# A change to a kernel

A Trainium2 kernel in raw Bass. Each change is traced through the code before it is run; then its result is given, and at the end why.

## The inputs

From the reference program:

~~~python
D_MODEL = 1024
BATCH = 1
SEQ = 1024
DEPTH = 1
DEC_BATCH = 8
DEC_SEQ = 8
PAST_LEN = 2048
PAGE_SIZE = 128
N_HEADS = 8
N_KV_HEADS = 2
REP = N_HEADS // N_KV_HEADS
HEAD_DIM = 64
ATTN_WIDTH = N_HEADS * HEAD_DIM
KV_WIDTH = N_KV_HEADS * HEAD_DIM
WINDOW = 128
ATTN_BLOCK = WINDOW
ROT_DIM = HEAD_DIM // 4
ROPE_THETA = 500000.0
NEG_INF = -1e30
SSM_WIDTH = D_MODEL - ATTN_WIDTH
SSM_GROUP = 16
N_SSM_GROUPS = SSM_WIDTH // SSM_GROUP
SSM_STATE = 64
IN_WIDTH = ATTN_WIDTH + 2 * KV_WIDTH + SSM_WIDTH
PEER_HEADS = 8
N_KEYS = 128
N_EXPERTS = N_KEYS * N_KEYS
PEER_TOPK = 16
PEER_QDIM = 256
PEER_HALF = PEER_QDIM // 2
PEER_CHUNK = 128
RMS_EPS = 1e-5
kernel_name = 'hymba_swa_s5_peer_step'
~~~

The reference program's inputs, by name, type and shape:

~~~text
x_prompt: float32 [1, 1024, 1024]
x_sample: float32 [8, 8, 1024]
cache_k: float32 [1, 8, 128, 2, 64]
cache_v: float32 [1, 8, 128, 2, 64]
state_ssm_re: float32 [1, 8, 32, 64]
state_ssm_im: float32 [1, 8, 32, 64]
norm_mix: float32 [1, 1024]
w_in: float32 [1, 1024, 1280]
b_in: float32 [1, 1280]
attn_sinks: float32 [1, 8]
ssm_lam_re: float32 [1, 32, 64]
ssm_lam_im: float32 [1, 32, 64]
ssm_log_step: float32 [1, 32]
ssm_b_re: float32 [1, 32, 64, 16]
ssm_b_im: float32 [1, 32, 64, 16]
ssm_c_re: float32 [1, 32, 16, 64]
ssm_c_im: float32 [1, 32, 16, 64]
ssm_d: float32 [1, 512]
ssm_w_glu: float32 [1, 512, 512]
ssm_b_glu: float32 [1, 512]
norm_attn_out: float32 [1, 512]
norm_ssm_out: float32 [1, 512]
w_out: float32 [1, 1024, 1024]
norm_ffn: float32 [1, 1024]
peer_w_query: float32 [1, 1024, 2048]
peer_sub_keys: float32 [1, 8, 2, 128, 128]
peer_u: float32 [1, 16384, 1024]
peer_v: float32 [1, 16384, 1024]
norm_final: float32 [1024]
~~~

## The kernel

This version passes the check below. Parts that the changes do not touch are left out, as marked.

~~~python
from contextlib import ExitStack
import concourse.bass as bass
import numpy as np
from concourse import mybir
F32 = mybir.dt.float32
U32 = mybir.dt.uint32
ALU = mybir.AluOpType
ACT = mybir.ActivationFunctionType
AX = mybir.AxisListType
P = 128
D = 1024
KD = D // P
SEQ, NB, DEC = 1024, 8, 8
NS_ROWS = NB * DEC
PT = SEQ // P
ROWS_PAD = (PT + 1) * P
assert 2 * NS_ROWS == P
PAST = 2048
HEADS, KV, REP, HD = 8, 2, 4, 64
AW = HEADS * HD
W = 128
ROT = HD // 4
HALF = ROT // 2
SW = D - AW
GRP, CH, ST = 32, 16, 64
assert PT % 2 == 0
# ... lines 27 to 30 left out
IN_W = AW + 2 * KV * HD + SW
U_COL = AW + 2 * KV * HD
EH, KEYS, TOPK, QH = 8, 128, 16, 128
EPS = 1e-5
NEG = float(np.float32(-1e30))
SCALE = HD ** -0.5
TWO_PI = 2 * np.pi
# ... lines 38 to 41 left out
class Count:
    def __init__(self, sem, step=1):
        self.sem, self.step = sem, step
        self.first = 2 if step == 1 else 1
    def prime(self, eng):
        assert self.step == 1
        eng.sem_inc(self.sem, 1)
    def mark(self, ins):
        ins.then_inc(self.sem, 16 if self.step >= 16 else 1)
    def of(self, eng, t):
        if isinstance(t, int) and t + self.first <= 0:
            return
        eng.wait_ge(self.sem, (t + self.first) * self.step)
    def held(self, eng, t):
        self.of(eng, t)
        eng.nop(nofuse=True)
class Steps:
    def __init__(self, sem):
        self.sem, self.n = sem, 0
    def mark(self, ins):
        self.n += 1
        ins.then_inc(self.sem, 1)
        return self.n
    def chain(self, eng, ins):
        self.mark(ins)
        eng.wait_ge(self.sem, self.n)
# ... lines 68 to 70 left out
    def sb(self, name, shape, dt=F32):
        return self.ctx.enter_context(self.nc.sbuf_tensor(name, shape, dt))
# ... lines 73 to 81 left out
def bcast(ap, n, dim):
    shape = list(ap.shape)
    return ap.unsqueeze(dim).to_broadcast(shape[:dim] + [n] + shape[dim:])
def mix_tokens(nc, sems, a, s, shared, par):
    with ExitStack() as ctx:
        c = Core(nc, ctx, sems)
        w_in = c.sb("w_in", [P, KD, IN_W])
        w_top, g_attn, ident, half = shared.w_top, shared.g_attn, shared.ident, shared.half
        b_in = c.sb("b_in", [P, IN_W])
        g_mix = c.sb("g_mix", [P, KD])
        sink = c.sb("sink", [P, HEADS])
# ... lines 93 to 96 left out
        xs = c.sb("xs", [P, D])
        xT = c.sb("xT", [P, KD, P])
        pj = c.sb("pj", [P, 2, IN_W])
        rt = c.sb("rt", [P, 4, HEADS + KV, HALF])
        qT = c.sb("qT", [P, REP, P])
        kT = c.sb("kT", [P, 2, P])
        vb = c.sb("vb", [P, 2, P])
# ... lines 104 to 121 stand in the diff
        zeroed = c.sem("zeroed_a")
        x_in = [c.sem("x_in_even"), c.sem("x_in_odd")]
        tables_in, xk_in = c.count("tables_in", 32), c.count("xk_in", 16)
# ... lines 125 to 133 stand in the diff
        def x_is_in(eng, t, p):
            eng.wait_ge(x_in[p], (t - p + 2) * 8)
        def steps(eng, step):
            step(0, 0, first=True)
            with eng.Fori(0, PT // 2 - 1) as i:
                step(i * 2 + 1, 1)
                step(i * 2 + 2, 0)
            step(PT - 1, 1, last=True)
        with nc.Block() as block:
            @block.sync
            def _(sp):
                def load_x(t, p):
                    k["xs_done"].held(sp, t - 2)
                    sp.dma_start(xt[:, p, :], a["x"][bass.ts(t, P), :]).then_inc(x_in[p], 16)
                def load_tables(t, p):
                    k["maxed"].held(sp, t - 2)
                    tables_in.held(sp, t - 1)
                    tables_in.mark(sp.dma_start(rope[:, p, :], a["rope"][bass.ts(t, P), :]))
                    tables_in.mark(sp.dma_start(mask[:, p, :], a["mask"][bass.ts(t, P), :]))
                def load_residual(t, p):
                    xk_in.held(sp, t - 1)
                    xk_in.mark(sp.dma_start(xk[:, p, :], a["x"][bass.ts(t, P), :]))
                def store_x1(t, p):
                    k["x1_done"].held(sp, t)
                    x1_out.mark(sp.dma_start(s["x1"][bass.ts(t, P), :], xk[:, p, :]))
                def store_u(t, p):
                    k["pj_done"].held(sp, t)
                    u_out.held(sp, t - 1)
                    u_out.mark(sp.dma_start(s["u"][bass.ts(t, P), :], pj[:, p, U_COL:]))
                def step(t, p, first=False, last=False):
# ... lines 164 to 166 left out
                    if not first:
                        store_x1(t - 1, 1 - p)
                        x1_out.held(sp, t - 1)
# ... lines 170 to 174 left out
                sp.dma_start(ident[:], a["ident"]).then_inc(weights, 16)
                sp.dma_start(g_mix[:], a["g_mix"]).then_inc(weights, 16)
                sp.dma_start(half[:], a["minus_half"]).then_inc(weights, 16)
                sp.dma_start(b_in[:], a["b_in"].to_broadcast([P, IN_W])).then_inc(weights, 16)
                w_rows = a["w_in"].rearrange("(k p) n -> p k n", p=P)
                for b in (2, 0, 1):
                    lo, hi = W_COLS[b]
                    sp.dma_start(w_in[:, :, lo:hi], w_rows[:, :, lo:hi]).then_inc(w_in_in[b], 16)
                    if b == 2:
                        par.load(sp, a)
# ... lines 185 to 191 stand in the diff
                sp.dma_start(shared.vc[:], a["cache_v"].rearrange("b j n -> j b n")).then_inc(shared.caches_in, 16)
                sp.dma_start(shared.mask_s[:], a["mask_s"]).then_inc(shared.caches_in, 16)
                sp.dma_start(shared.sink_s[:], a["sink_s"]).then_inc(shared.caches_in, 16)
                steps(sp, step)
                k["roped"].held(sp, PT)
                sp.dma_start(a["new_k_prompt"], pj[:, 1, AW:AW + KV * HD]).then_inc(kept, 16)
                sp.dma_start(a["new_v_prompt"], pj[:, 1, AW + KV * HD:U_COL]).then_inc(kept, 16)
                sp.dma_start(s["pj"], pj[0:NS_ROWS, 0, 0:U_COL]).then_inc(kept, 16)
                store_x1(PT - 1, 1)
                sp.wait_ge(kept, 16 * 3)
                x1_out.held(sp, PT - 1)
# ... lines 203 to 209 stand in the diff
                    mid.mark(pool.tensor_scalar(ms, src, 1.0 / width, EPS, ALU.mult, ALU.add))
                    mid.held(pool, t)
                    done.mark(pool.tensor_tensor(out, ms, half[:], ALU.pow))
                def rstd_x(t):
# ... lines 214 to 220 stand in the diff
                    cos = bcast(rope[:, p, 0:HALF], HEADS + KV, 1)
                    sin = bcast(rope[:, p, HALF:], HEADS + KV, 1)
                    tables_in.held(pool, t)
                    k["pj_done"].held(pool, t)
                    k["roped"].held(pool, t - 1)
                    pool.tensor_tensor(rt[:, 0], x1, cos, ALU.mult)
                    pool.tensor_tensor(rt[:, 1], x2, sin, ALU.mult)
                    pool.tensor_tensor(rt[:, 2], x2, cos, ALU.mult)
                    k["rope_mul"].mark(pool.tensor_tensor(rt[:, 3], x1, sin, ALU.mult))
                    k["rope_mul"].held(pool, t)
# ... lines 231 to 243 stand in the diff
                rstd_x(0)
                rstd_x(1)
                rotate(0, 0)
                steps(pool, step)
# ... lines 248 to 265 stand in the diff
                    k["p_turned"].of(act, t - 1)
                    k["den_done"].of(act, t - 1)
                    for h in range(HEADS):
                        nc.scalar.activation(pr[:, h, :], sc[:, h, :], ACT.Exp, bias=nm[:, h:h + 1],
                                             accum_out=rs[:, h:h + 1])
                    k["probs_done"].mark(nc.scalar.activation(es, sd, ACT.Exp))
                    if not last:
                        squares(t + 2, p)
                    k["p_turned"].of(act, t)
                    k["weighed"].of(act, t - 1)
                    nc.scalar.activation(ptr[:, 0:4, :].rearrange("p a n -> p (a n)"), SCf[:, 0:512], ACT.Copy)
                    k["ptr_act"].mark(nc.scalar.activation(
                        ptr[:, 4:8, :].rearrange("p a n -> p (a n)"), SCf[:, 512:1024], ACT.Copy))
                squares(0, 0)
# ... lines 280 to 289 stand in the diff
                    k["ssx_done"].of(dve, t)
                    x_is_in(dve, t, p)
                    k["xs_done"].mark(nc.vector.tensor_scalar(xs[:], xt[:, p, :], rsx, None, ALU.mult))
                def take_columns(t):
                    k["x_turned"].of(dve, t)
                    k["projected"].of(dve, t - 1)
                    for b in range(2):
                        ins = nc.vector.tensor_tensor(
                            xT[:, 4 * b:4 * b + 4, :], PJ[:, b, :].rearrange("p (k n) -> p k n", n=P),
                            bcast(g_mix[:, 4 * b:4 * b + 4], P, 2), ALU.mult)
                    k["xT_done"].mark(ins)
                def take_projection(t, p):
                    k["projected"].of(dve, t)
                    u_out.of(dve, t - 2)
                    k["v_kept"].of(dve, t - 2)
# ... lines 305 to 346 stand in the diff
                    for h in range(HEADS):
                        ins = nc.vector.tensor_tensor_reduce(
                            sc[:, h, :], SC[:, h // 2, h % 2, :], mask[:, p, :], SCALE, sink[:, h:h + 1],
                            ALU.add, ALU.max, mx[:, h:h + 1])
                    k["maxed"].mark(ins)
                    k["maxed"].of(dve, t)
                    nc.vector.tensor_scalar(nm, mx, -1.0, None, ALU.mult)
                    k["shifted"].mark(nc.vector.tensor_tensor(sd, sink[:], mx, ALU.subtract))
# ... lines 355 to 364 stand in the diff
                        par.input_matrices(nc, dve)
                    take_projection(t + 1, 1 - p)
                    k["p_turned"].of(dve, t)
                    k["weighed"].of(dve, t - 1)
                    nc.vector.tensor_copy(ptr[:, 8:12, :].rearrange("p a n -> p (a n)"), SCf[:, 1024:1536])
                    k["ptr_dve"].mark(nc.vector.tensor_copy(
                        ptr[:, 12:16, :].rearrange("p a n -> p (a n)"), SCf[:, 1536:2048]))
                dve.wait_ge(weights, 16 * N_W)
                normalise(0, 0)
                take_columns(0)
                par.on_vector(nc, dve)
# ... lines 376 to 388 stand in the diff
                    k["pj_done"].of(pe, t - 1)
                    for j in range(KD):
                        ins = nc.tensor.transpose(PJ[:, j // 4, (j % 4) * P:(j % 4 + 1) * P],
                                                  xs[:, j * P:(j + 1) * P], ident[:])
                    k["x_turned"].mark(ins)
                def project(t):
                    k["xT_done"].of(pe, t)
                    for b in (2, 0, 1):
                        lo, hi = W_COLS[b]
                        if isinstance(t, int) and t == 0:
                            pe.wait_ge(w_in_in[b], 16)
                        if b == 0:
                            k["x1_done"].of(pe, t - 2)
                        for j in range(KD):
# ... lines 403 to 413 stand in the diff
                        for j in range(AW // P):
                            ins = nc.tensor.matmul(PJ[:, b, :], aT[:, j, :], w_top[:, j, 512 * b:512 * b + 512],
                                                   start=(j == 0), stop=(j == AW // P - 1))
                    k["mixed"].mark(ins)
                def step(t, p, first=False, last=False):
                    k["roped"].of(pe, t)
                    k["ptr_act"].of(pe, t - 1)
                    k["ptr_dve"].of(pe, t - 1)
                    for r in range(REP):
                        nc.tensor.transpose(QK[:, r * P:(r + 1) * P], pj[:, p, r * P:(r + 1) * P], ident[:])
                    k["qk_turned"].mark(nc.tensor.transpose(
# ... lines 425 to 433 stand in the diff
                                               start=True, stop=True)
                    k["scored"].mark(ins)
                    if not first:
# ... lines 437 to 443 stand in the diff
                            n = 2 * h + w
                            ins = nc.tensor.transpose(SCf[:, n * P:(n + 1) * P], pr[:, h, w * W:(w + 1) * W], ident[:])
                    k["p_turned"].mark(ins)
# ... lines 447 to 465 stand in the diff
    def __init__(self, core, phase):
        self.core, self.phase, self.sems = core, phase, {}
    def __getitem__(self, name):
        if name not in self.sems:
            self.sems[name] = self.core.sem(f"{self.phase}_{name}")
        return self.sems[name]
def mix_samples(nc, sems, a, s, shared):
    with ExitStack() as ctx:
        c = Core(nc, ctx, sems)
        w_top, g_attn, ident, half = shared.w_top, shared.g_attn, shared.ident, shared.half
        R, NK = NS_ROWS, W + DEC
        qkv = c.sb("qkv_s", [R, U_COL])
        kc, vc, mask, sink = shared.kc, shared.vc, shared.mask_s, shared.sink_s
        xr = c.sb("xr_s", [R, D])
        vn = c.sb("vn", [DEC, NB, P])
        qT = c.sb("qT_s", [P, NB, REP, DEC])
        kT = c.sb("kT_s", [P, NB, NK])
        sc = c.sb("sc_s", [P, 4, NK])
        pr = c.sb("pr_s", [P, 4, NK])
        ptb = c.sb("ptb", [P, 4, P])
        ptn = c.sb("ptn", [DEC, 4, P])
        small = c.sb("small_s", [P, 8, 4])
        stat = c.sb("stat_s", [P, 4])
        oS = c.sb("o_s", [P, 4, HD])
        at = c.sb("at_s", [R, AW])
        at2 = c.sb("at2_s", [R, AW])
        aT = c.sb("aT_s", [P, AW // P, R])
        mx, nm, sd, es, rs, den, rden = (small[:, i, :] for i in range(7))
        ss, ms, rstd = (stat[0:R, i:i + 1] for i in range(3))
        TR = c.ps("TR", [P, 512])
        KB = c.ps("KB", [P, NB, P])
        SS = c.ps("SS", [P, KV, 512])
        PO = c.ps("PO", [P, 2, 512])
        ev = Once(c, "s")
        xr_in = c.sem("xr_in_s")
        vn_in, qkv_in, back_in, stores = c.sem("vn_in"), c.sem("qkv_in"), c.sem("back_in"), c.sem("stores_s")
        def back(eng, hf):
            eng.wait_ge(ev["o_out"], 16)
# ... lines 504 to 510 stand in the diff
            def _(sp):
                sp.dma_start(qkv[:], s["pj"]).then_inc(qkv_in, 16)
                sp.dma_start(vn[:], s["pj"][:, AW + KV * HD:U_COL].rearrange("(b i) n -> i b n", i=DEC)).then_inc(vn_in, 16)
                sp.dma_start(xr[:], a["x"][SEQ:SEQ + R, :]).then_inc(xr_in, 16)
                for n, lo in (("k", AW), ("v", AW + KV * HD)):
                    out = a[f"new_{n}_sample"]
                    sp.dma_start(out[:, 0:W - DEC, :], a[f"cache_{n}"][:, DEC:W, :]).then_inc(stores, 16)
                    sp.dma_start(out[:, W - DEC:W, :], s["pj"][:, lo:lo + KV * HD].rearrange("(b i) n -> b i n", i=DEC)).then_inc(stores, 16)
# ... lines 519 to 526 left out
            def _(pool):
                pool.wait_ge(ev["ss"], 1)
                pool.tensor_scalar(ms, ss, 1.0 / AW, EPS, ALU.mult, ALU.add).then_inc(ev["ms"], 1)
                pool.wait_ge(ev["ms"], 1)
                pool.tensor_tensor(rstd, ms, half[0:R, :], ALU.pow).then_inc(ev["rstd"], 1)
            @block.scalar
            def _(act):
                act.wait_ge(ev["q_turned"], 1)
                nc.scalar.activation(qT[:], TR[:, 0:REP * R].rearrange("p (r b i) -> p b r i", r=REP, i=DEC), ACT.Copy)
                nc.scalar.activation(kT[:, :, W:NK], TR[:, REP * R:5 * R].rearrange("p (b i) -> p b i", i=DEC),
                                     ACT.Copy).then_inc(ev["qT"], 1)
                act.wait_ge(ev["shifted"], 1)
                for n in range(4):
                    nc.scalar.activation(pr[:, n, :], sc[:, n, :], ACT.Exp, bias=nm[:, n:n + 1], accum_out=rs[:, n:n + 1])
                nc.scalar.activation(es, sd, ACT.Exp).then_inc(ev["probs"], 1)
                act.wait_ge(ev["p_turned"], 1)
                nc.scalar.activation(ptb[:].rearrange("p n m -> p (n m)"), KB[:, 0:4, :].rearrange("p n m -> p (n m)"),
                                     ACT.Copy).then_inc(ev["ptb"], 1)
                nc.scalar.activation(ptn[:].rearrange("p n m -> p (n m)"),
                                     KB[0:DEC, 4:8, :].rearrange("p n m -> p (n m)"), ACT.Copy).then_inc(ev["ptn"], 1)
                back(act, 1)
            @block.vector
            def _(dve):
# ... lines 550 to 552 left out
                dve.wait_ge(ev["scored"], 1)
                for g in range(KV):
                    for hf in range(2):
                        n = 2 * g + hf
                        ins = nc.vector.tensor_tensor_reduce(
                            sc[:, n, :], SS[:, g, hf * NK:(hf + 1) * NK], mask[:], SCALE, sink[:, g:g + 1],
                            ALU.add, ALU.max, mx[:, n:n + 1])
                ins.then_inc(ev["maxed"], 1)
                dve.wait_ge(ev["maxed"], 1)
                nc.vector.tensor_scalar(nm, mx, -1.0, None, ALU.mult)
                nc.vector.tensor_tensor(sd.rearrange("p (g f) -> p g f", g=KV), bcast(sink[:], 2, 2),
                                        mx.rearrange("p (g f) -> p g f", g=KV), ALU.subtract).then_inc(ev["shifted"], 1)
                dve.wait_ge(ev["probs"], 1)
                nc.vector.tensor_tensor(den, rs, es, ALU.add).then_inc(ev["den"], 1)
                dve.wait_ge(ev["den"], 1)
                nc.vector.reciprocal(rden, den).then_inc(ev["rden"], 1)
                dve.wait_ge(ev["rden"], 1)
                dve.wait_ge(ev["weighed"], 1)
                nc.vector.tensor_tensor(oS[:], PO[:, 0, 0:4 * HD].rearrange("p (n d) -> p n d", d=HD),
                                        bcast(rden, HD, 2), ALU.mult).then_inc(ev["o_done"], 1)
                dve.wait_ge(xr_in, 16)
                dve.wait_ge(back_in, 16 * NB * KV)
                nc.vector.tensor_tensor_reduce(at2[:], at[:], at[:], 1.0, 0.0, ALU.mult, ALU.add, ss).then_inc(ev["ss"], 1)
                dve.wait_ge(ev["ss"], 1)
                dve.wait_ge(ev["rstd"], 1)
                nc.vector.tensor_scalar(at2[:], at[:], rstd, None, ALU.mult).then_inc(ev["at2"], 1)
                dve.wait_ge(ev["a_turned"], 1)
                nc.vector.tensor_tensor(aT[:], TR[:, 0:4 * R].rearrange("p (k n) -> p k n", n=R), bcast(g_attn[:], R, 2),
                                        ALU.mult).then_inc(ev["aT"], 1)
                dve.wait_ge(ev["mixed"], 1)
                for b in range(2):
                    row = xr[:, 512 * b:512 * b + 512]
                    ins = nc.vector.tensor_tensor(row, PO[0:R, b, :], row, ALU.add)
                ins.then_inc(ev["x1"], 1)
            @block.tensor
            def _(pe):
                pe.wait_ge(qkv_in, 16)
                for r in range(5):
                    ins = nc.tensor.transpose(TR[:, r * R:(r + 1) * R], qkv[:, r * P:(r + 1) * P], ident[0:R, 0:R])
                ins.then_inc(ev["q_turned"], 1)
                pe.wait_ge(shared.caches_in, 16 * 4)
                for b in range(NB):
                    ins = nc.tensor.transpose(KB[:, b, :], kc[:, b, :], ident[:])
# ... lines 596 to 598 left out
                for g in range(KV):
                    for b in range(NB):
                        row = 32 * (b % 4)
                        ins = nc.tensor.matmul(SS[row:row + 32, g, (b // 4) * NK:(b // 4 + 1) * NK],
                                               qT[g * HD:(g + 1) * HD, b].rearrange("p r i -> p (r i)"),
                                               kT[g * HD:(g + 1) * HD, b, :], start=True, stop=True)
                ins.then_inc(ev["scored"], 1)
                pe.wait_ge(ev["probs"], 1)
                for n in range(4):
                    nc.tensor.transpose(KB[:, n, :], pr[:, n, 0:W], ident[:])
                for n in range(4):
                    ins = nc.tensor.transpose(KB[0:DEC, 4 + n, :], pr[:, n, W:NK], ident[:])
                ins.then_inc(ev["p_turned"], 1)
# ... lines 612 to 614 left out
                for b in range(NB):
                    for g in range(KV):
                        n, row = 2 * g + b // 4, 32 * (b % 4)
                        out = PO[row:row + 32, 0, n * HD:(n + 1) * HD]
                        nc.tensor.matmul(out, ptb[:, n, row:row + 32], vc[:, b, g * HD:(g + 1) * HD], start=True, stop=False)
                        ins = nc.tensor.matmul(out, ptn[:, n, row:row + 32], vn[:, b, g * HD:(g + 1) * HD],
                                               start=False, stop=True)
                ins.then_inc(ev["weighed"], 1)
                pe.wait_ge(ev["at2"], 1)
                for j in range(AW // P):
                    ins = nc.tensor.transpose(TR[:, j * R:(j + 1) * R], at2[:, j * P:(j + 1) * P], ident[0:R, 0:R])
                ins.then_inc(ev["a_turned"], 1)
                pe.wait_ge(ev["aT"], 1)
                for b in range(2):
                    for j in range(AW // P):
                        ins = nc.tensor.matmul(PO[0:R, b, :], aT[:, j, :], w_top[:, j, 512 * b:512 * b + 512],
                                               start=(j == 0), stop=(j == AW // P - 1))
                ins.then_inc(ev["mixed"], 1)
def mul(eng, st, dst, x, y, t1, t2, part):
    if part == 0:
        eng.tensor_tensor(t1, x[0], y[0], ALU.mult)
        st.chain(eng, eng.tensor_tensor(t2, x[1], y[1], ALU.mult))
        st.chain(eng, eng.tensor_tensor(dst, t1, t2, ALU.subtract))
        return
    eng.tensor_tensor(t1, x[0], y[1], ALU.mult)
    st.chain(eng, eng.tensor_tensor(t2, x[1], y[0], ALU.mult))
    st.chain(eng, eng.tensor_tensor(dst, t1, t2, ALU.add))
def reduce_angle(eng, st, r, k, x, quarter):
    st.chain(eng, eng.tensor_scalar(k, x, 1.0 / TWO_PI, 0.25 if quarter else 0.0, ALU.mult, ALU.add))
    st.chain(eng, eng.tensor_scalar(k, k, ROUND, None, ALU.add))
    st.chain(eng, eng.tensor_scalar(k, k, ROUND, None, ALU.subtract))
    st.chain(eng, eng.scalar_tensor_tensor(r, k, -PI_HI, x, ALU.mult, ALU.add))
    st.chain(eng, eng.scalar_tensor_tensor(r, k, -PI_LO, r, ALU.mult, ALU.add))
    if quarter:
        st.chain(eng, eng.tensor_scalar(r, r, float(np.float32(np.pi / 2)), None, ALU.add))
    st.chain(eng, eng.tensor_scalar(r, r, PI_MAX, -PI_MAX, ALU.min, ALU.max))
class SsmParameters:
    def __init__(self, c):
        self.WBt = [c.sb(f"WBt_{x}", [P, PAIRS, P]) for x in "ri"]
        self.WC = [c.sb(f"WC_{x}", [P, PAIRS, (L + 1) * CH]) for x in "ri"]
        self.T1, self.T2 = (c.sb(f"T{i}", [P, PAIRS * (L + 1) * CH]) for i in (1, 2))
# ... lines 656 to 663 left out
        self.v = {n: c.sb(f"v_{n}", [P, PAIRS]) for n in
                  "dt lrdt th mag mag8 k r1 r2 k2 sin cos den t t2 m1 zr zi ph k3 q1 q2 k4 us uc g1 g2".split()}
# ... lines 666 to 690 left out
    def on_vector(self, nc, dve):
# ... lines 692 to 696 left out
        def tell(eng, name):
            eng.sem_inc(ev[name], 1)
# ... lines 699 to 771 left out
        self.w_top = c.sb("w_top", [P, AW // P, D])
        self.g_attn = c.sb("g_attn", [P, AW // P])
        self.ident = c.sb("ident", [P, P])
        self.half = c.sb("minus_half", [P, 1])
def run_ssm(nc, sems, a, s, par):
    with ExitStack() as ctx:
        c = Core(nc, ctx, sems)
        ident = c.sb("ident_c", [P, P])
# ... lines 780 to 801 left out
        def tell(eng, name):
            eng.sem_inc(ev[name], 1)
        with nc.Block() as block:
            @block.sync
            def _(sp):
                sp.dma_start(ident[:], a["ident"]).then_inc(loads, 16)
# ... lines 808 to 885 left out
            def _(dve):
# ... lines 887 to 897 left out
                tt(K16[:, :, 0:CH], K16[:, :, 0:CH], dd[:], ALU.add).then_inc(ev["k16"], 1)
# ... lines 899 to 992 left out
class PerTile:
    def __init__(self, sem, per):
        self.sem, self.n, self.base, self.per = sem, 0, 0, per
    def chain(self, eng, t, ins, nop=False):
        self.n += 1
        ins.then_inc(self.sem, 1)
        eng.wait_ge(self.sem, self.n if t is None else self.base + t * self.per + self.n)
# ... lines 1000 to 1006 left out
def retrieve_experts(nc, sems, a, s):
    with ExitStack() as ctx:
        c = Core(nc, ctx, sems)
        KS, NSLOT, RING, DG, BATCH, LEAD = TOPK, EH * TOPK, 8, 4, 2, 3
# ... lines 1011 to 1030 left out
        ident = c.sb("ident_d", [P, P])
# ... lines 1032 to 1038 left out
        S = c.sb("S", [P, EH, KEYS])
# ... lines 1040 to 1060 left out
        stat = c.sb("stat_e", [P, 16])
# ... lines 1062 to 1085 left out
        def row_is_in(eng, t, s_):
            eng.wait_ge(uv_in[s_ % RING], t * (16 * NSLOT // RING) + 16 * (s_ // RING + 1))
# ... lines 1088 to 1096 left out
        with nc.Block() as block:
            @block.sync
            def _(sp):
# ... lines 1100 to 1118 left out
                sp.dma_start(ident[:], a["ident"]).then_inc(early, 16)
# ... lines 1120 to 1122 left out
                sp.dma_start(w_bot[:], a["w_out"][AW:D, :].rearrange("(k p) n -> p k n", p=P)).then_inc(bottom, 16)
# ... lines 1124 to 1160 left out
            def _(act):
# ... lines 1162 to 1164 left out
                def prepare(t, h, j):
                    at = (h, j)
# ... lines 1167 to 1209 left out
                def activate(t, s_):
                    cols = slice(s_, s_ + BATCH)
                    act.wait_ge(dots, t * NSLOT + s_ + BATCH)
                    A(act_w[:, cols], dot[:, cols], ACT.Gelu).then_inc(gelus, 1)
# ... lines 1214 to 1267 left out
            def _(dve):
# ... lines 1269 to 1287 left out
                def prepare(t, h, j):
                    at = (h, j)
# ... lines 1290 to 1364 left out
                def product(t, s_):
# ... lines 1366 to 1370 left out
                    V.tensor_tensor_reduce(row, row, xn[:, g, :], 1.0, 0.0, ALU.mult, ALU.add, dot[:, s_:s_ + 1]).then_inc(dots, 1)
# ... lines 1372 to 1403 left out
                for n in ("zb_done yn_done ynT_done xr_done xn_done topped_a topped_b idx_ready idx_rest nmax_done gate_ready gate_rest picked "
                          "acc_taken ss_o_done ms_y_done ms_x_done ms_o_done out_ready").split():
# ... lines 1406 to 1420 left out
                with dve.Fori(0, PT - 1) as t:
                    retrieve("steady", t)
                dch.turn_ends()
                retrieve("eighth", PT - 1)
                dch.turn_ends()
                retrieve("samples", PT)
            @block.tensor
            def _(pe):
                def prepare(t, h, j):
                    at = (h, j)
                    if at == (0, 4):
# ... lines 1432 to 1434 left out
                        for n in range(SW // P):
                            ins = nc.tensor.transpose(TQ[:, 0, n * P:(n + 1) * P], y[:, n * P:(n + 1) * P], ident[:])
                        k["y_turned"].mark(ins)
                    elif at == (0, 9):
# ... lines 1439 to 1444 left out
                    elif at == (1, 11):
# ... lines 1446 to 1448 left out
                        for n in range(SW // P):
                            ins = nc.tensor.transpose(TQ[:, 0, n * P:(n + 1) * P], y[:, n * P:(n + 1) * P], ident[:])
                        k["yn_turned"].mark(ins)
                    elif at in ((2, 1), (2, 3)):
                        b = int(at == (2, 3))
# ... lines 1454 to 1460 left out
                    elif at == (2, 15):
                        k["xn_done"].of(pe, t)
                        for n in range(KD):
                            ins = nc.tensor.transpose(TQ[:, n // 4, (n % 4) * P:(n % 4 + 1) * P],
                                                      xn_next[:, n * P:(n + 1) * P], ident[:])
# ... lines 1466 to 1479 left out
                    elif at in ((3, 13), (4, 10)):
# ... lines 1481 to 1488 left out
                    elif at == (7, 14):
# ... lines 1490 to 1501 left out
                def begin(t):
                    k["xr_done"].of(pe, t)
                    k["acc_taken"].of(pe, t - 1)
                    for b in range(2):
                        ins = nc.tensor.matmul(ACC[:, b, :], ident[:], xr[:, 512 * b:512 * b + 512],
# ... lines 1507 to 1529 left out
                for n in ("picks_spread xn_spread_a xn_spread_b y_turned z_done yn_turned bot_done xn_turned q_a q_b q_c q_d s_a s_b acc_begun").split():
# ... lines 1531 to 1544 left out
                with pe.Fori(0, PT - 1) as t:
                    retrieve("steady", t)
                retrieve("eighth", PT - 1)
                retrieve("samples", PT)
# ... lines 1549 to 1564 left out
def host_layout(x):
    f = {n: np.ascontiguousarray(np.asarray(v)) for n, v in x.items()}
    rows = np.zeros((ROWS_PAD, D), np.float32)
    rows[:SEQ] = f["x_prompt"].reshape(SEQ, D)
    rows[SEQ:SEQ + NS_ROWS] = f["x_sample"].reshape(NS_ROWS, D)
    pos = np.zeros(ROWS_PAD, np.float32)
    pos[:SEQ] = np.arange(SEQ)
    pos[SEQ:SEQ + NS_ROWS] = np.tile(PAST + np.arange(DEC), NB)
    inv = np.float32(500000.0) ** (-np.arange(HALF, dtype=np.float32) * np.float32(2.0) / np.float32(ROT))
    ang = pos[:, None] * inv[None, :].astype(np.float32)
    rope = np.concatenate([np.cos(ang), np.sin(ang)], axis=1).astype(np.float32)
    q, key = np.arange(P)[:, None], np.arange(W)[None, :]
    off = np.float32(NEG / SCALE)
    mask = np.zeros((ROWS_PAD, 2 * W), np.float32)
    for t in range(PT):
        own = np.where(key <= q, 0, off)
        before = np.where((key > q) & (t > 0), 0, off)
        mask[t * P:(t + 1) * P] = np.concatenate([own, before] if t % 2 == 0 else [before, own], axis=1)
    i, key = (np.arange(P) % DEC)[:, None], np.arange(W + DEC)[None, :]
    mask_s = np.where((key > i) & (key <= W + i), 0, off).astype(np.float32)
    def pairs(v):
        v = v.reshape(PAIRS, 2, ST, *v.shape[2:])
        return np.ascontiguousarray(np.moveaxis(v, 0, 2).reshape(2 * ST, PAIRS, *v.shape[3:]))
    cols = np.concatenate([np.arange(AW).reshape(KV, REP, HD).transpose(1, 0, 2).ravel(), np.arange(AW, IN_W)])
    out = {
        "x": rows, "rope": rope, "mask": mask, "mask_s": mask_s,
        "ident": np.eye(P, dtype=np.float32), "stack": np.tile(np.eye(P // 2, dtype=np.float32), (2, 1)),
        "spread": np.concatenate([np.tile(np.eye(P // 2, dtype=np.float32), (1, 2)) if r == g else np.zeros((P // 2, P), np.float32)
                                  for r in range(2) for g in range(2)]).reshape(2, 2, P // 2, P).transpose(0, 2, 1, 3).reshape(P, 2 * P),
# ... lines 1594 to 1600 stand in the diff
        "sink_s": np.ascontiguousarray(np.broadcast_to(
            f["attn_sinks"].reshape(KV, 1, REP, 1), (KV, 4, REP, DEC)).reshape(KV, P).T),
        "w_out": f["w_out"][0], "w_glu": f["ssm_w_glu"][0], "b_glu": f["ssm_b_glu"].reshape(1, SW),
        "cache_k": f["cache_k"].reshape(NB, W, KV * HD), "cache_v": f["cache_v"].reshape(NB, W, KV * HD),
        "h0_re": pairs(np.moveaxis(f["state_ssm_re"][0], 0, 2)), "h0_im": pairs(np.moveaxis(f["state_ssm_im"][0], 0, 2)),
        "lam_re": pairs(f["ssm_lam_re"][0]), "lam_im": pairs(f["ssm_lam_im"][0]),
        "log_step": pairs(np.broadcast_to(f["ssm_log_step"][0][:, None], (GRP, ST))),
        "b_re": pairs(f["ssm_b_re"][0]), "b_im": pairs(f["ssm_b_im"][0]),
        "c_re": pairs(np.swapaxes(f["ssm_c_re"][0], 1, 2)), "c_im": pairs(np.swapaxes(f["ssm_c_im"][0], 1, 2)),
        "d_skip": f["ssm_d"].reshape(1, SW),
        "w_query": f["peer_w_query"][0],
        "keys": np.ascontiguousarray(np.transpose(f["peer_sub_keys"][0], (3, 0, 1, 2)).reshape(QH, EH * 2 * KEYS)),
        "place": np.arange(62, dtype=np.float32).reshape(1, 62),
        "uv_table": np.concatenate([f["peer_u"][0], f["peer_v"][0]], axis=1),
    }
    return {n: np.ascontiguousarray(v) for n, v in out.items()}
OUTPUTS = {
    "y": (SEQ + NS_ROWS, D), "new_k_prompt": (W, KV * HD), "new_v_prompt": (W, KV * HD),
    "ssm_re_prompt": (P, PAIRS), "ssm_im_prompt": (P, PAIRS),
    "new_k_sample": (NB, W, KV * HD), "new_v_sample": (NB, W, KV * HD),
    "ssm_re_sample": (P, PAIRS, NB), "ssm_im_sample": (P, PAIRS, NB),
}
SCRATCH = {
    "u": (ROWS_PAD, SW), "x1": (ROWS_PAD, D), "pj": (NS_ROWS, U_COL),
    "attn_s": (P, 4 * HD), "y_ssm": (ROWS_PAD, SW),
}
def kernel(**inputs):
# ... lines 1628 to 1637 left out
    got = {n: np.asarray(r[f"out_{n}"]) for n in OUTPUTS}
    def groups(v):
        v = np.moveaxis(v.reshape(2, ST, PAIRS, *v.shape[2:]), 2, 0)
        return v.reshape(GRP, ST, *v.shape[3:])
    def state(n, sample):
        v = groups(got[n])
        return np.moveaxis(v, 2, 0)[None] if sample else v[None, None]
    window = (1, 1, W, KV, HD)
    windows = (1, NB, W, KV, HD)
    return (got["y"][:SEQ].reshape(1, SEQ, D), got["y"][SEQ:].reshape(NB, DEC, D),
            got["new_k_prompt"].reshape(window), got["new_v_prompt"].reshape(window),
            state("ssm_re_prompt", False), state("ssm_im_prompt", False),
            got["new_k_sample"].reshape(windows), got["new_v_sample"].reshape(windows),
            state("ssm_re_sample", True), state("ssm_im_sample", True))
~~~

## The check

Each version is built for the chip and then run in the instruction-level simulator with its race detector on. The run must end, and the outputs must be finite and agree with the reference within bounds. A version can fail by a data race, a semaphore race, a deadlock, NaN or inf, wrong values, a read of memory that it has not written, or a refusal by the build. The simulator fills memory that was never written with NaN and refuses most reads of bytes that still belong to an earlier tile. The race detector takes semaphore waits and drains, with what follows from them, as order. Queue order serves between TensorE's matmuls and transposes, except in the row-tile case below; on another engine it does not order a compute instruction's write after an earlier compute instruction's read, whatever the distance. It also counts as data races, when nothing orders them, two engines on one PSUM bank and 32-partition quadrant, reads included; two matmuls from different row tiles of one tiling mode into one bank and quadrant; and two Pool instructions in which different Q7 cores both read or both write the same 16 partitions, the cores being counted from each operand's start partition. A wait on an engine's compute instruction covers its earlier compute instructions. Most reads of SBUF or PSUM bytes last written under another tensor's name are refused, padding included.

## Change 1, to the kernel above

~~~diff
--- before.py
+++ after.py
@@ -104,18 +104,19 @@
         sc = c.sb("sc", [P, HEADS, 2 * W])
         pr = c.sb("pr", [P, HEADS, 2 * W])
         ptr = c.sb("ptr", [P, 2 * HEADS, P])
-        at = c.sb("at", [P, AW])
-        at2 = c.sb("at2", [P, AW])
-        aT = c.sb("aT", [P, AW // P, P])
+        sq = c.sb("sq", [P, REP, P])
+        aT = c.sb("aT", [P, REP, P])
+        ones = c.sb("ones", [P, 1])
         small = c.sb("small_a", [P, 8, HEADS])
         stat = c.sb("stat_a", [P, 8])
         mx, nm, sd, es, rs, den, rden = (small[:, i, :] for i in range(7))
-        ssx, msx, rsx, ssa, msa, rsa = (stat[:, i:i + 1] for i in range(6))
+        ssx, msx, rsx, msa, rsa = (stat[:, i:i + 1] for i in range(5))
         PJ = c.ps("PJ", [P, 3, 512])
         SC = c.ps("SC", [P, 4, 2, 2 * W])
         X = c.ps("X", [P, 512])
         QK = SC[:, 2:4, :, :].rearrange("p b c n -> p (b c n)")
         SCf = SC[:, :, :, :].rearrange("p b c n -> p (b c n)")
+        ptr_g = ptr[:].rearrange("p (g r w) n -> p g w r n", g=KV, w=2)
         weights, late = c.sem("weights_in"), c.sem("late_in")
         w_in_in = [c.sem(f"w_in_in{b}") for b in range(3)]
         kept = c.sem("kv_out")
@@ -125,9 +126,9 @@
         u_out = c.count("u_out", 16)
         x1_out = c.count("x1_out", 16)
         names = ("ssx_done rsx_done xs_done x_turned xT_done projected pj_done roped v_kept qk_turned "
-                 "qkT_done scored maxed shifted probs_done p_turned ptr_act ptr_dve weighed at_done "
-                 "ssa_done rsa_done at2_done a_turned aT_done mixed x1_done msx_done msa_done rope_mul "
-                 "den_done rden_done").split()
+                 "qkT_done scored maxed shifted probs_done p_turned ptr_act ptr_dve weighed "
+                 "sq_done summed rsa_done aT_done mixed x1_done msx_done msa_done rope_mul "
+                 "den_done rden_done normed").split()
         k = {n: c.count(n) for n in names}
         N_W = 4
         W_COLS = ((0, 512), (512, U_COL), (U_COL, IN_W))
@@ -185,7 +186,7 @@
                 load_tables(0, 0)
                 sp.dma_start(sink[:], a["sink"].to_broadcast([P, HEADS])).then_inc(late, 16)
                 sp.dma_start(g_attn[:], a["g_attn"]).then_inc(late, 16)
-                sp.dma_start(w_top[:], a["w_out"][0:AW, :].rearrange("(k p) n -> p k n", p=P)).then_inc(late, 16)
+                sp.dma_start(w_top[:], a["w_top"].rearrange("(k p) n -> p k n", p=P)).then_inc(late, 16)
                 load_residual(0, 0)
                 store_u(0, 0)
                 sp.dma_start(shared.kc[:], a["cache_k"].rearrange("b j n -> j b n")).then_inc(shared.caches_in, 16)
@@ -203,7 +204,7 @@
                 u_out.held(sp, PT)
             @block.gpsimd
             def _(pool):
-                for n in ("roped", "rsx_done", "msx_done", "v_kept", "rsa_done", "msa_done", "rope_mul"):
+                for n in ("roped", "rsx_done", "msx_done", "v_kept", "rsa_done", "rope_mul"):
                     k[n].prime(pool)
                 def rstd(t, src, ms, out, width, ready, mid, done):
                     ready.held(pool, t)
@@ -214,7 +215,9 @@
                     k["xs_done"].held(pool, t - 1)
                     rstd(t, ssx, msx, rsx, D, k["ssx_done"], k["msx_done"], k["rsx_done"])
                 def rstd_a(t):
-                    rstd(t, ssa, msa, rsa, AW, k["ssa_done"], k["msa_done"], k["rsa_done"])
+                    k["msa_done"].held(pool, t)
+                    k["x1_done"].held(pool, t - 1)
+                    k["rsa_done"].mark(pool.tensor_tensor(rsa, msa, half[:], ALU.pow))
                 def rotate(t, p):
                     heads = pj[:, p, 0:AW + KV * HD].rearrange("p (h d) -> p h d", d=HD)
                     x1, x2 = heads[:, :, 0:HALF], heads[:, :, HALF:ROT]
@@ -231,13 +234,14 @@
                     pool.tensor_tensor(x1, rt[:, 0], rt[:, 1], ALU.subtract)
                     k["roped"].mark(pool.tensor_tensor(x2, rt[:, 2], rt[:, 3], ALU.add))
                 def step(t, p, first=False, last=False):
+                    k["weighed"].held(pool, t - 1)
+                    k["v_kept"].mark(pool.tensor_copy(vb[:, p, :], pj[:, p, AW + KV * HD:U_COL]))
                     if not first:
                         rstd_a(t - 1)
-                    k["weighed"].held(pool, t - 1)
-                    k["v_kept"].mark(pool.tensor_copy(vb[:, p, :], pj[:, p, AW + KV * HD:U_COL]))
                     if not last:
                         rstd_x(t + 2)
                     rotate(t + 1, 1 - p)
+                pool.memset(ones[:], 1.0).then_inc(zeroed, 1)
                 pool.memset(kT[:, 1, :], 0.0).then_inc(zeroed, 1)
                 pool.memset(vb[:, 1, :], 0.0).then_inc(zeroed, 1)
                 pool.wait_ge(weights, 16 * N_W)
@@ -248,18 +252,24 @@
                 rstd_a(PT - 1)
             @block.scalar
             def _(act):
-                for n in ("ssx_done", "qkT_done", "probs_done", "ptr_act"):
+                for n in ("ssx_done", "qkT_done", "probs_done", "ptr_act", "sq_done"):
                     k[n].prime(act)
+                def square_attention(t):
+                    k["weighed"].of(act, t)
+                    k["summed"].of(act, t - 1)
+                    k["sq_done"].mark(nc.scalar.activation(sq[:].rearrange("p r n -> p (r n)"), X[:], ACT.Square))
                 def squares(t, p):
                     x_is_in(act, t, p)
                     k["x_turned"].of(act, t - 1)
                     k["msx_done"].of(act, t - 1)
                     k["ssx_done"].mark(nc.scalar.activation(xs[:], xt[:, p, :], ACT.Square, accum_out=ssx))
                 def step(t, p, first=False, last=False):
+                    if not first:
+                        square_attention(t - 1)
                     k["qk_turned"].of(act, t)
                     k["scored"].of(act, t - 1)
                     if first:
-                        act.wait_ge(zeroed, 2)
+                        act.wait_ge(zeroed, 3)
                     nc.scalar.activation(qT[:].rearrange("p r n -> p (r n)"), QK[:, 0:512], ACT.Copy)
                     k["qkT_done"].mark(nc.scalar.activation(kT[:, p, :], QK[:, 512:512 + P], ACT.Copy))
                     k["shifted"].of(act, t)
@@ -280,10 +290,11 @@
                 squares(1, 1)
                 par.on_scalar(nc, act)
                 steps(act, step)
+                square_attention(PT - 1)
             @block.vector
             def _(dve):
-                for n in ("xs_done", "xT_done", "pj_done", "maxed", "shifted", "ptr_dve", "at_done", "ssa_done",
-                          "at2_done", "aT_done", "x1_done", "den_done", "rden_done"):
+                for n in ("xs_done", "xT_done", "pj_done", "maxed", "shifted", "ptr_dve", "msa_done",
+                          "aT_done", "x1_done", "den_done", "rden_done", "normed"):
                     k[n].prime(dve)
                 def normalise(t, p):
                     k["rsx_done"].of(dve, t)
@@ -305,42 +316,35 @@
                     for b, (lo, hi) in enumerate(W_COLS):
                         ins = nc.vector.tensor_tensor(pj[:, p, lo:hi], PJ[:, b, 0:hi - lo], b_in[:, lo:hi], ALU.add)
                     k["pj_done"].mark(ins)
-                def divide(t):
+                def take_attention(t):
                     k["weighed"].of(dve, t)
-                    k["rden_done"].of(dve, t)
-                    k["at2_done"].of(dve, t - 1)
-                    k["at_done"].mark(nc.vector.tensor_tensor(
-                        at[:].rearrange("p (h d) -> p h d", d=HD), X[:].rearrange("p (h d) -> p h d", d=HD),
-                        bcast(rden, HD, 2), ALU.mult))
-                    k["at_done"].of(dve, t)
-                    k["a_turned"].of(dve, t - 1)
-                    k["ssa_done"].mark(nc.vector.tensor_tensor_reduce(at2[:], at[:], at[:], 1.0, 0.0,
-                                                                      ALU.mult, ALU.add, ssa))
-                def normalise_out(t):
-                    k["ssa_done"].of(dve, t)
-                    k["rsa_done"].of(dve, t)
-                    k["at2_done"].mark(nc.vector.tensor_scalar(at2[:], at[:], rsa, None, ALU.mult))
-                def take_out_columns(t):
-                    k["a_turned"].of(dve, t)
                     k["mixed"].of(dve, t - 1)
                     k["aT_done"].mark(nc.vector.tensor_tensor(
-                        aT[:], X[:].rearrange("p (k n) -> p k n", n=P), bcast(g_attn[:], P, 2), ALU.mult))
+                        aT[:], X[:].rearrange("p (r n) -> p r n", n=P), bcast(g_attn[:], P, 2), ALU.mult))
+                def mean_square(t):
+                    k["summed"].of(dve, t)
+                    k["rsa_done"].of(dve, t - 1)
+                    k["msa_done"].mark(nc.vector.tensor_scalar(msa, X[:, 0:1], 1.0 / AW, EPS, ALU.mult, ALU.add))
+                def normalise_probs(t):
+                    k["rden_done"].of(dve, t)
+                    for h in range(HEADS):
+                        ins = nc.vector.tensor_scalar(pr[:, h, :], pr[:, h, :], rden[:, h:h + 1], None, ALU.mult)
+                    k["normed"].mark(ins)
                 def add_residual(t, p):
                     k["mixed"].of(dve, t)
+                    k["rsa_done"].of(dve, t)
                     xk_in.of(dve, t)
                     for b in range(2):
                         half_row = xk[:, p, 512 * b:512 * b + 512]
-                        ins = nc.vector.tensor_tensor(half_row, PJ[:, b, :], half_row, ALU.add)
+                        ins = nc.vector.scalar_tensor_tensor(half_row, PJ[:, b, :], rsa, half_row, ALU.mult, ALU.add)
                     k["x1_done"].mark(ins)
                 def step(t, p, first=False, last=False):
                     if not first:
-                        divide(t - 1)
+                        take_attention(t - 1)
                     normalise(t + 1, 1 - p)
-                    if not first:
-                        normalise_out(t - 1)
                     take_columns(t + 1)
                     if not first:
-                        take_out_columns(t - 1)
+                        mean_square(t - 1)
                     k["scored"].of(dve, t)
                     k["probs_done"].of(dve, t - 1)
                     tables_in.held(dve, t)
@@ -355,10 +359,11 @@
                     if not first:
                         add_residual(t - 1, 1 - p)
                     k["probs_done"].of(dve, t)
-                    k["at_done"].of(dve, t - 1)
+                    k["normed"].of(dve, t - 1)
                     k["den_done"].mark(nc.vector.tensor_tensor(den, rs, es, ALU.add))
                     k["den_done"].of(dve, t)
                     k["rden_done"].mark(nc.vector.reciprocal(rden, den))
+                    normalise_probs(t)
                     if first:
                         par.output_matrices(nc, dve)
                     if last:
@@ -376,13 +381,12 @@
                 take_projection(0, 0)
                 dve.wait_ge(late, 16 * 3)
                 steps(dve, step)
-                divide(PT - 1)
-                normalise_out(PT - 1)
-                take_out_columns(PT - 1)
+                take_attention(PT - 1)
+                mean_square(PT - 1)
                 add_residual(PT - 1, 1)
             @block.tensor
             def _(pe):
-                for n in ("x_turned", "projected", "qk_turned", "scored", "p_turned", "weighed", "a_turned", "mixed"):
+                for n in ("x_turned", "projected", "qk_turned", "scored", "p_turned", "weighed", "summed", "mixed"):
                     k[n].prime(pe)
                 def turn_x(t):
                     k["xs_done"].of(pe, t)
@@ -403,11 +407,12 @@
                             ins = nc.tensor.matmul(PJ[:, b, 0:hi - lo], xT[:, j, :], w_in[:, j, lo:hi],
                                                    start=(j == 0), stop=(j == KD - 1))
                     k["projected"].mark(ins)
-                def turn_out(t):
-                    k["at2_done"].of(pe, t)
-                    for j in range(AW // P):
-                        ins = nc.tensor.transpose(X[:, j * P:(j + 1) * P], at2[:, j * P:(j + 1) * P], ident[:])
-                    k["a_turned"].mark(ins)
+                def sum_squares(t):
+                    k["sq_done"].of(pe, t)
+                    k["aT_done"].of(pe, t)
+                    for r in range(REP):
+                        ins = nc.tensor.matmul(X[:, 0:1], sq[:, r, :], ones[:], start=(r == 0), stop=(r == REP - 1))
+                    k["summed"].mark(ins)
                 def mix(t):
                     k["aT_done"].of(pe, t)
                     for b in range(2):
@@ -425,9 +430,9 @@
                         QK[:, 512:512 + P], pj[:, p, AW:AW + KV * HD], ident[:]))
                     turn_x(t + 1)
                     if not first:
-                        turn_out(t - 1)
+                        sum_squares(t - 1)
                     k["qkT_done"].of(pe, t)
-                    for h in range(HEADS):
+                    for h in (g * REP + r for r in range(REP) for g in range(KV)):
                         g, r = divmod(h, REP)
                         ins = nc.tensor.matmul(SC[:, h // 2, h % 2, :], qT[g * HD:(g + 1) * HD, r, :],
                                                kT[g * HD:(g + 1) * HD, :, :].rearrange("p a n -> p (a n)"),
@@ -437,7 +442,7 @@
                         k["xT_done"].of(pe, t + 1)
                         mix(t - 1)
                     project(t + 1)
-                    k["probs_done"].of(pe, t)
+                    k["normed"].of(pe, t)
                     k["maxed"].of(pe, t)
                     for h in range(HEADS):
                         for w in range(2):
@@ -447,19 +452,18 @@
                     k["ptr_act"].of(pe, t)
                     k["ptr_dve"].of(pe, t)
                     k["v_kept"].of(pe, t)
-                    k["aT_done"].of(pe, t - 1)
-                    for h in range(HEADS):
-                        g = h // REP
-                        for w in range(2):
-                            ins = nc.tensor.matmul(X[:, h * HD:(h + 1) * HD], ptr[:, 2 * h + w, :],
-                                                   vb[:, w, g * HD:(g + 1) * HD], start=(w == 0), stop=(w == 1))
+                    k["msa_done"].of(pe, t - 1)
+                    for w in range(2):
+                        for g in range(KV):
+                            ins = nc.tensor.matmul(X[g * HD:(g + 1) * HD, :], vb[:, w, g * HD:(g + 1) * HD], ptr_g[:, g, w],
+                                                   start=(w == 0), stop=(w == 1))
                     k["weighed"].mark(ins)
                 pe.wait_ge(weights, 16 * N_W)
                 turn_x(0)
                 project(0)
                 pe.wait_ge(late, 16 * 3)
                 steps(pe, step)
-                turn_out(PT - 1)
+                sum_squares(PT - 1)
                 k["pj_done"].of(pe, PT)
                 mix(PT - 1)
 class Once:
@@ -504,7 +508,7 @@
             for b in range(4 * hf, 4 * hf + 4):
                 for g in range(KV):
                     src = s["attn_s"][32 * (b % 4):32 * (b % 4) + 32, (2 * g + hf) * HD:(2 * g + hf + 1) * HD]
-                    eng.dma_start(at[b * DEC:(b + 1) * DEC, g * 256:(g + 1) * 256].rearrange("i (r d) -> i r d", d=HD),
+                    eng.dma_start(at[b * DEC:(b + 1) * DEC, :].rearrange("i (r g d) -> i g r d", g=KV, d=HD)[:, g],
                                   src.rearrange("(r i) d -> i r d", i=DEC)).then_inc(back_in, 16)
         with nc.Block() as block:
             @block.sync
@@ -1594,7 +1598,8 @@
         "minus_half": np.full((P, 1), -0.5, np.float32),
         "w_in": f["w_in"][0][:, cols], "b_in": f["b_in"].reshape(1, IN_W)[:, cols],
         "g_mix": np.ascontiguousarray(f["norm_mix"].reshape(KD, P).T),
-        "g_attn": np.ascontiguousarray(f["norm_attn_out"].reshape(AW // P, P).T),
+        "g_attn": np.ascontiguousarray(f["norm_attn_out"].reshape(AW)[cols[:AW]].reshape(AW // P, P).T),
+        "w_top": f["w_out"][0][cols[:AW]],
         "g_ssm": np.ascontiguousarray(f["norm_ssm_out"].reshape(SW // P, P).T),
         "g_ffn": f["norm_ffn"].reshape(1, D), "g_final": f["norm_final"].reshape(1, D),
         "sink": f["attn_sinks"].reshape(1, HEADS),
~~~

### Trace

1. The diff in order.
- Buffers: `at`, `at2` go; `sq` [128,4,128] and `ones` [128,1] arrive; `aT` keeps its size; `ssa` goes; `ptr_g` is a view of `ptr`.
- Counts: `at_done`, `ssa_done`, `at2_done`, `a_turned` go; `sq_done`, `summed`, `normed` arrive; `msa_done` moves to Vector.
- sync: `w_top` is loaded from `a["w_top"]`.
- Pool: `rstd_a` is only the power; `v_kept` moves ahead of it; `ones` is memset.
- Scalar: `square_attention` reads X, writes `sq`; `zeroed` wait goes to 3.
- Vector: `take_attention` reads X into `aT`; `mean_square` reads X column 0; `normalise_probs` scales `pr`; `add_residual` multiplies by `rsa`.
- TensorE: `sum_squares` replaces `turn_out`; score order changes; X takes the attention output transposed.
- Samples: `at` columns go to (r g d). Host: `g_attn` and `w_top` permuted.

2. Layout. Does the permutation agree everywhere? `cols[:AW]` orders rows as r*128 + g*64 + d. The weighing matmul writes `X[g * HD:(g + 1) * HD, :]` with columns (r n), so chunk r of `aT` has partition g*64+d: row r*128+g*64+d of `w_top`. `ptr[:, 2h+w]` with h=4g+r is index 8g+2r+w, which is "(g r w)". In the samples, `"i (r g d) -> i g r d"` then `[:, g]` gives columns r*128+g*64+d. `g_attn` is permuted alike. Consistent.

3. Arithmetic. Probabilities are divided by the denominator before weighing, so X is normalised attention. `sq` summed over partitions and four r's with `ones` gives 512 squares per token in `X[:, 0:1]`, tokens on partitions. Scaling by 1/512, adding EPS and raising to -0.5 gives `rsa`; applied after `mix`, a per-token factor commutes with the matmul. The value is right.

4. Counts. A prime makes the semaphore 1, and `of(t)` waits for t+2. `summed` is primed on TensorE, `sq_done` on Scalar, `normed` and `msa_done` on Vector, each the marking engine; `msa_done` is dropped from Pool's list. At t=0, `of(-1)` waits for 1, met by the prime. `ones`: three memsets add to `zeroed`; Scalar waits for 3 at step 0, and `sum_squares` comes behind a later `sq_done`. Closed.

5. Score order: h runs 0,4,1,5,2,6,3,7, so banks `h // 2` run 0,2,0,2,1,3,1,3. Rows 0-63 (g=0) write banks 0 and 1, rows 64-127 (g=1) banks 2 and 3. Different row tiles never share a bank. In the weighing, K is the full 128; g=0 writes partitions 0-63, g=1 64-127, so the two open groups sit in different quadrants and `start=(w == 0)` of one leaves the other's bits alone.

6. Deadlock at a middle trip, t=3. TensorE runs `turn_x(4)`, then `sum_squares(2)` waiting on `sq_done(2)` and `aT_done(2)`. Scalar gives the first at the head of step 3 after `weighed(2)`; Vector gives the second at the head of its step 3 after `weighed(2)` and `mixed(1)`. Vector then does normalise, `take_columns(4)` and `mean_square(2)`, which needs `summed(2)` and `rsa_done(1)`. Pool takes `weighed(2)`, copies v, then `rstd_a(2)` on `msa_done(2)` and `x1_done(1)`. `add_residual(2)` waits for `mixed(2)` and `rsa_done(2)`; `project(4)`, b==0, waits for `x1_done(2)`. No cycle. The last trip's tail is square on Scalar, take, mean and `add_residual` on Vector, `rstd_a(7)` on Pool, `sum_squares(7)` and `mix(7)` on TensorE: it drains.

7. Writes into X after reads. `sum_squares(t)` overwrites column 0 after both `sq_done(t)` and `aT_done(t)`, so it follows both full reads. `mean_square(t)` follows `summed(t)`. The next weighing waits for `msa_done(t - 1)`, which transitively covers those. Each TensorE write of X is guarded.

8. The two full reads of X against each other. Scalar: `k["weighed"].of(act, t)`, `k["summed"].of(act, t - 1)`, then `activation(sq, X[:], ACT.Square)`. Vector: `k["weighed"].of(dve, t)`, `k["mixed"].of(dve, t - 1)`, then `tensor_tensor(aT, X[:] ..., g_attn)`. X is [128,512] fp32, one 2 KiB bank in all four quadrants. Does anything order these reads?

9. First occurrence, t=0 inside step 1. After `weighed` reaches 2, Scalar also needs `summed` at 1 and Vector `mixed` at 1; both are primes. Scalar's preceding work is `ptr_act(0)`, Vector's `ptr_dve(0)`, and TensorE has waited for both before weighing. Vector does not wait for `sq_done`; Scalar does not wait for `aT_done`. The only joint wait is TensorE's, in `sum_squares`, after both. At t=3, `summed(2)` follows earlier trips' reads and `mixed(2)` likewise; neither involves the current pair. The tail, `square_attention(7)` beside `take_attention(7)`, is the same.

10. Could reading twice be harmless? The Trainium skill on PSUM lists ScalarE-read with VectorE-read on one bank and quadrant among the pairings that raise a collision, with wrong data to the readers. The check counts it as a data race, reads included. The old code had only Vector reading X. By contrast `ptr` evacuation splits Scalar onto SCf banks 0 and 1 and Vector onto banks 2 and 3.

11. Remaining places. `normalise_probs` writes `pr` in place after `rden_done`; TensorE transposes after `normed`; Scalar rewrites `pr` after `p_turned(t - 1)`. `rsa` is rewritten by Pool after `x1_done(t - 1)`; `msa` by Vector after `rsa_done(t - 1)`. `sq` is rewritten after `summed(t - 1)`. `add_residual` takes one PSUM tensor, and `mean_square` one: legal. SBUF shrinks, as two [128,512] buffers become one.

12. Weighing. Numbers, counts and slots hold, and no build refusal appears. The pair in steps 8 and 9 has no order on any schedule and repeats for every tile, so the forecast is a data race on bank X between Scalar and Vector, met in step 1.

Verdict before the run: it fails with a data race (chance of passing: 4 in 100).

### Result

The version failed with a data race.

~~~text
PsumBankConflict: PSUM bank conflict (core 0): DVE READ(X) and the earlier Activation READ(X) both use PSUM bank 7, partitions 0-31, and nothing orders them: the earlier instruction is Activation instruction #24 and engine DVE is only synchronized with Activation instructions through #23.
Prior Instruction I-507 : ACT Activation wait:S[summed]>=R[Activation_tmp_504] out=[dt.float32@sq_set:[[512, 128], [1, 512]]] in=[dt.float32@X_set:[[512, 128], [1, 512]], 0, 1, 0] func=ActivationFunctionType.Square  update:S[sq_done]++1
Current Instruction I-843 : DVE TensorTensor wait:S[mixed]>=R[DVE_tmp_840] out=[dt.float32@aT_set:[[512, 128], [1, 512]]] in=[dt.float32@X_set:[[512, 128], [1, 512]], dt.float32@g_attn_set:[[4, 128], [1, 4], [0, 128]]] op=AluOpType.mult  update:S[aT_done]++1
  Fil
~~~

## Trying a fix

Steps 8 and 9 found this pair. I-507 is the Scalar `ACT.Square` into `sq`, and I-843 the Vector multiply into `aT`. Both read X, bank 7. Vector knows Activation only through #23, so a repair must put #24, marked `sq_done`, ahead of I-843. The message breaks off at "Fil".

~~~diff
--- before.py
+++ after.py
@@ -318,4 +318,5 @@
                     k["pj_done"].mark(ins)
                 def take_attention(t):
+                    k["sq_done"].of(dve, t)
                     k["weighed"].of(dve, t)
                     k["mixed"].of(dve, t - 1)
~~~

Vector now reads X only after Scalar's square, in the loop and the tail alike. `square_attention(t)` needs `weighed(t)` and `summed(t - 1)`, neither of which waits on `take_attention(t)`, so no cycle arises. The next `sq_done` mark follows `summed(t)`, hence `aT_done(t)` and the new wait. No buffer or count is added. The remaining risk is a later fault that the early stop hid, in left-out lines or the in-place probabilities; the printed waits there look closed. Chance of passing: 88 in 100.

The patched version passed the check.

The run confirms the new wait in `take_attention`, for the loop and for tile 7; the patched version was not run on a chip. It cures the fault: the two reads of X no longer run side by side, and Vector's work behind `take_attention` waits for the square too. "a repair must put #24, marked `sq_done`, ahead of I-843" is too strong: a wait on `aT_done` in `square_attention` would order the pair too.

## Why change 1 failed

The deciding rule is the stated check: two engines on one PSUM bank and quadrant need an order between them, reads included. A shared producer, `weighed`, gives none. Before the change no order between readers was needed, as only Vector read X. A chip is exposed too: the Trainium skill's PSUM page measures overlapping ScalarE and VectorE reads of one bank and quadrant as a collision with mostly wrong data.

The trace in hindsight. Steps 8 and 9 decided it, and step 10 supplied the rule on reads; all three hold. The failing run stopped at the conflict and so left the counts and waits of steps 4 and 6 untested to the end. The patched version ran through and passed, which bears them out together with the layout and arithmetic of steps 2 and 3. No second fault showed.

To carry over. When a change gives a second engine a read of a PSUM bank and quadrant that one engine read alone, look for an order between the two readers, by a wait of one on the other or through a chain of waits; a shared wait on the producer alone leaves them unordered, and unordered reads of one bank and quadrant by two engines can collide.
